# A change to a kernel

A Trainium2 kernel in raw Bass. Each change is traced through the code before it is run; then its result is given, and at the end why.

## The inputs

From the reference program:

~~~python
D_MODEL = 2048
BATCH = 1
SEQ = 256
DEPTH = 1
DEC_BATCH = 8
DEC_SEQ = 1
PAST_LEN = 256
PAGE_SIZE = 128
N_META = 16
SB_HEADS = 16
SB_HEAD_DIM = 64
D_ATTN = SB_HEADS * SB_HEAD_DIM
SB_SCALE = SB_HEAD_DIM ** -0.5
SB_BIAS_INIT = -7.0
Q_BLOCK = 128
D_CONV = D_MODEL // 2
CONV_WIDTH = 31
PEER_HEADS = 8
PEER_N_KEYS = 128
PEER_N_EXPERTS = PEER_N_KEYS * PEER_N_KEYS
PEER_QUERY_DIM = 256
PEER_HALF = PEER_QUERY_DIM // 2
PEER_TOPK = 16
PEER_TOKEN_CHUNK = 128
IN_COLS = 3 * D_ATTN + 2 * D_CONV + 2 * D_MODEL
SPLITS = (D_ATTN, 2 * D_ATTN, 3 * D_ATTN, 3 * D_ATTN + 2 * D_CONV, 3 * D_ATTN + 2 * D_CONV + D_MODEL)
RMS_EPS = 1e-6
LN_EPS = 1e-5
kernel_name = "hybrid_stickbreak_conformer_peer_step"
_drawn_inputs = setup_inputs
def setup_inputs(seed: int = 0) -> dict:
    key = jax.random.key(seed)
    ks = jax.random.split(key, 24)
    n_pages = PAST_LEN // PAGE_SIZE
    n_used = DEC_BATCH * n_pages
    n_pool = n_used + (n_used + 3) // 4
    f32 = jnp.float32
    def nrm(k, shape, scale):
        return jax.random.normal(k, shape, f32) * scale
    page_table = jax.random.permutation(ks[0], n_pool)[:n_used].reshape(DEC_BATCH, n_pages).astype(jnp.int32)
    return {
        'x_prompt': nrm(ks[1], (BATCH, SEQ, D_MODEL), 1.0),
        'x_sample': nrm(ks[2], (DEC_BATCH, DEC_SEQ, D_MODEL), 1.0),
        'cache_k': nrm(ks[3], (DEPTH, n_pool, PAGE_SIZE, SB_HEADS, SB_HEAD_DIM), 1.0),
        'cache_v': nrm(ks[4], (DEPTH, n_pool, PAGE_SIZE, SB_HEADS, SB_HEAD_DIM), 1.0),
        'state_conv': nrm(ks[5], (DEPTH, DEC_BATCH, CONV_WIDTH - 1, D_CONV), 0.5),
        'page_table': page_table,
        'meta_tokens': nrm(ks[6], (N_META, D_MODEL), 1.0),
        'norm_mix_g': 1.0 + nrm(ks[7], (DEPTH, D_MODEL), 0.02),
        'w_in': nrm(ks[8], (DEPTH, D_MODEL, IN_COLS), D_MODEL ** -0.5),
        'sb_bias': SB_BIAS_INIT + nrm(ks[22], (DEPTH, SB_HEADS), 0.1),
        'w_dw': nrm(ks[9], (DEPTH, CONV_WIDTH, D_CONV), CONV_WIDTH ** -0.5),
        'b_dw': nrm(ks[10], (DEPTH, D_CONV), 0.02),
        'conv_ln_g': 1.0 + nrm(ks[11], (DEPTH, D_CONV), 0.02),
        'conv_ln_b': nrm(ks[12], (DEPTH, D_CONV), 0.02),
        'w_branch_attn': nrm(ks[13], (DEPTH, D_ATTN, D_MODEL), D_ATTN ** -0.5),
        'w_branch_conv': nrm(ks[14], (DEPTH, D_CONV, D_MODEL), D_CONV ** -0.5),
        'w_out': nrm(ks[15], (DEPTH, D_MODEL, D_MODEL), D_MODEL ** -0.5),
        'norm_ffn_g': 1.0 + nrm(ks[16], (DEPTH, D_MODEL), 0.02),
        'w_query': nrm(ks[17], (DEPTH, D_MODEL, PEER_HEADS * PEER_QUERY_DIM), D_MODEL ** -0.5),
        'sub_keys': nrm(ks[18], (DEPTH, 2, PEER_N_KEYS, PEER_HALF), PEER_HALF ** -0.5),
        'expert_u': nrm(ks[19], (DEPTH, PEER_N_EXPERTS, D_MODEL), D_MODEL ** -0.5),
        'expert_v': nrm(ks[20], (DEPTH, PEER_N_EXPERTS, D_MODEL), 0.5 * PEER_HEADS ** -0.5),
        'norm_final_g': 1.0 + nrm(ks[21], (D_MODEL,), 0.02),
    }
def setup_inputs(seed=0):
    import zlib
    import numpy as np
    out = dict(_drawn_inputs(seed))
    spreads = {}
    factors = {'cache_k': 3.058,
     'cache_v': 2.873,
     'sb_bias': 8.0,
     'b_dw': 3.749,
     'conv_ln_g': 4.952,
     'conv_ln_b': 5.439,
     'w_branch_attn': 2.854,
     'norm_ffn_g': 4.301,
     'norm_final_g': 2.759}
    for name, (base, spread) in spreads.items():
        noise = np.random.default_rng([zlib.crc32(name.encode()), seed]).standard_normal(out[name].shape)
        drawn = base * np.exp(spread * noise) if base else spread * noise
        out[name] = __import__('jax').numpy.asarray(drawn.astype(out[name].dtype))
    for name, factor in factors.items():
        out[name] = (out[name] * factor).astype(out[name].dtype)
    return out
~~~

## The kernel

This version passes the check below. Parts that the changes do not touch are left out, as marked.

~~~python
from contextlib import ExitStack
import concourse.bass as bass
from concourse import mybir
F32 = mybir.dt.float32
F32R = mybir.dt.float32r
U32 = mybir.dt.uint32
I32 = mybir.dt.int32
ACT = mybir.ActivationFunctionType
ALU = mybir.AluOpType
AX_X = mybir.AxisListType.X
P = 128
D = 2048
KD = D // P
SEQ, DEC, META = 256, 8, 16
LIVE = SEQ + DEC
NT = LIVE + META
HEADS, HD = 16, 64
DA = HEADS * HD
KA = DA // P
DC = 1024
KC = DC // P
TAPS = 31
PAGES = 2
PH, PK = 8, 16
NK = 128
RMS_EPS, LN_EPS = 1e-6, 1e-5
HALF = 8
QT = HALF // 2
RAW, SPLIT = 4, 4
AHEAD = 3
T_IN, T_BR, T_OUT, T_QRY = 72, 16, 16, 16
PAIR_ATT = 24
PAIR_Q, PAIR_V, PAIR_GLU, PAIR_IN = 4, 12, 20, T_IN // 2
PAIR_BR = PAIR_IN + T_BR // 2
PAIR_OUT = PAIR_BR + T_OUT // 2
PAIR_QRY = PAIR_OUT + T_QRY // 2
PAIR_U = PAIR_QRY + NK // 2
HEAD_SPLITS = 28
DEC_PAIRS = 3
SPARE_TILE = 80
GT = 4
TG = 32
TD = LIVE - TG
PARTS = P // TG
TT = 3
NEG_BIG = -3.0e38
MASKED = -1.0e30
def spread(ap, at, count):
    wide = ap.unsqueeze(at)
    shape = list(wide.shape)
    shape[at] = count
    return wide.broadcast_to(shape)
def trunk(nc, *args):
    with ExitStack() as ctx:
        program(nc, ctx, *args)
def program(nc, ctx, weights, xT, gains, u_tiles, expert_v, v_rows, cache_k, cache_v, stateT, page_table, sb_bias,
          w_dwT, conv_vecs, sub_keysT, yT, kvT, conv_p, conv_s):
    at = {}
    base = 16512
    def place(name, offset, shape, dt=F32):
        size = 4
        for n in shape[1:]:
            size *= n
        t = nc.alloc_sbuf_tensor_at(name, shape, dt, offset=base + offset)
        at[name] = -(-(offset + size) // 32) * 32
        return t
# ... lines 67 to 72 stand in the diff
    gain = place("gain", at["iota"], [P, 3, KD])
    bias = place("bias", at["gain"], [P, HEADS])
    eps = place("eps", at["bias"], [P, 2])
    pages = place("pages", at["eps"], [P, DEC * PAGES], I32)
    page_f = place("page_f", at["pages"], [P, DEC * PAGES])
    part = place("part", at["page_f"], [P, 2])
    rows = place("rows", at["part"], [P, DEC * PAGES], I32)
    neg_tri = place("neg_tri", at["rows"], [P, P])
    neg_ones = place("neg_ones", at["neg_tri"], [P, P])
    mask = place("mask", at["neg_ones"], [P, P])
    pen = place("pen", at["mask"], [P, P])
    dw = place("dw", at["pen"], [P, KC, TAPS])
    cvec = place("cvec", at["dw"], [P, 3, KC])
    early = at["cvec"]
    ust = [place(f"ust{b}", at["rows"] + 1056 * b, [P, LIVE]) for b in range(2)]
    sums = place("sums", at["ust1"], [P, 2, TT, PH])
    gch = place("gch", at["sums"], [P, 3, TG])
    gw = place("gw", at["gch"], [P, TG])
    gu = place("gu", at["gw"], [P, TG])
    same = place("same", at["gu"], [P, TG])
    poff = place("poff", at["same"], [P, 2])
    assert at["poff"] <= early
    X = 38400
    assert early <= X
    gates = place("gates", X, [P, 2 * KD, LIVE])
    h2 = [place("h2_hi", X, [P, KD, LIVE], F32R), place("h2_lo", X + 16896, [P, KD, LIVE], F32R)]
    Y = X + 33792
    x = place("x", Y, [P, KD, NT])
    yc = place("yc", at["x"], [P, KC, LIVE])
    attn = place("attn", at["yc"], [P, KA, LIVE])
    qkv = place("qkv", at["attn"], [P, 3 * KA, NT])
    work = place("work", at["qkv"], [P, 4, NT])
    rstd = place("rstd", at["work"], [P, NT])
    root = place("root", at["rstd"], [P, NT])
    tmp = place("tmp", at["root"], [P, NT])
    Z = at["tmp"]
    h = [place("h_hi", Z, [P, KD, NT], F32R), place("h_lo", Z + 17920, [P, KD, NT], F32R)]
    PADC = TAPS - 1
    cv = place("cv", at["h_lo"], [P, KC, PADC + META + SEQ])
    st = place("st", at["cv"], [P, KC * DEC * PADC + PADC])
    sg = place("sg", at["st"], [P, NT])
    stp = place("stp", at["sg"], [P, DEC, PADC])
    stn = place("stn", at["stp"], [P, KC, DEC])
    sqs = place("sqs", Z + 17920, [P, KD, NT])
    qb = [place("qb0", X, [P, DA]), place("qb1", X + 11 * 1056, [P, DA])]
    prod = place("prod", at["qb0"], [P, DA])
    q8 = place("q8", at["qb0"], [DEC, DA])
    zd = place("zd", X + 8 * 1056, [P, DEC, PAGES, HEADS])
    ed = place("ed", at["zd"], [P, DEC, PAGES, HEADS])
    sd = place("sd", at["ed"], [P, DEC, PAGES, HEADS])
    assert at["sd"] <= X + 11 * 1056 and at["qb1"] <= X + 16 * 1056
    ring = place("ring", X + 16 * 1056, [P, 4, DA])
    assert at["ring"] <= Y
    GH = 4
    ZW, ZM = GH * 384, 256
    z = place("z", Y, [P, ZW + ZM])
    e = place("e", at["z"], [P, ZW + ZM])
    vn = place("vn", at["e"], [P, 2, 2, P])
    vb = place("vb", at["vn"], [GH * META, 2, P])
    assert at["vb"] <= at["x"]
    sp_ = place("sp_", at["stn"], [P, ZW + ZM])
    kvbd = place("kvbd", at["sp_"], [P, 2 * KA, GH * META])
    selb = place("selb", at["kvbd"], [P, 7 * META])
    tri16 = place("tri16", at["selb"], [GH * META, GH * META])
    m16 = place("m16", at["tri16"], [GH * META, GH])
    bm4 = place("bm4", at["m16"], [GH * META, HEADS // GH, GH])
    bm = place("bm", at["bm4"], [GH * META, HEADS // GH])
    heads8 = place("heads8", at["bm"], [P, 2, 2, 2])
    sel = place("sel", at["heads8"], [P, 2, 2])
    mk16 = place("mk16", at["sel"], [P, HEADS])
    assert at["mk16"] <= 212800
    epad = place("epad", at["stn"], [P, DEC * PAGES, 32])
    vm = [place("vm0", at["epad"], [P, DA]), place("vm1", at["z"], [P, DA])]
    assert at["vm0"] <= at["sp_"] and at["vm1"] <= at["e"]
    QK = at["attn"]
    at_p = [place("at_hi", QK, [P, KA, LIVE], F32R), place("at_lo", QK + 8448, [P, KA, LIVE], F32R)]
    cv_p = [place("cv_hi", QK + 16896, [P, KC, LIVE], F32R), place("cv_lo", QK + 25344, [P, KC, LIVE], F32R)]
    mx = [place("mx_hi", QK + 33792, [P, KD, LIVE], F32R), place("mx_lo", QK + 50688, [P, KD, LIVE], F32R)]
    t2 = place("t2", at["mx_lo"], [P, 2, LIVE])
    W2 = Y + 110592
    work2 = place("work2", W2, [P, 4, LIVE])
    acc2 = place("acc2", at["work2"], [P, LIVE])
    rstd2 = place("rstd2", at["acc2"], [P, LIVE])
    root2 = place("root2", at["rstd2"], [P, LIVE])
    tmp2 = place("tmp2", at["root2"], [P, LIVE])
    raw2 = [place("raw2_hi", QK, [P, KD, LIVE], F32R), place("raw2_lo", QK + 16896, [P, KD, LIVE], F32R)]
    W = place("W", Y, [P, NK, TD])
    cT = place("cT", at["W"], [P, 2, TD])
    wT = place("wT", at["cT"], [P, 2, TD], F32R)
    lhot = place("lhot", at["wT"], [P, 2, GT, NK], F32R)
    rhot = place("rhot", at["lhot"], [P, 2, GT, 2, NK], F32R)
    urg = place("urg", at["W"], [P, 2, 4, TD])
    gacc = place("gacc", at["urg"], [P, 2, HALF * P])
    gsel = place("gsel", Y, [P, 2, 2, PH * PK])
    scratch = place("scratch", Y, [P, NK * LIVE])
    assert at["gacc"] <= at["scratch"] and at["rhot"] <= at["scratch"]
    Wf = scratch[:]
    spare = SPARE_TILE * LIVE
    offs = [spare]
    def carve(n):
        a = offs[0]
        offs[0] += n
        return Wf[:, a:a + n]
    sc_all = carve(TT * 2 * PH * NK).rearrange("p (t q n) -> p t q n", t=TT, q=2 * PH)
    RT = 2
    sh = carve(RT * 2 * NK).rearrange("p (t q n) -> p t q n", t=RT, q=2)
    shd = carve(2 * NK).rearrange("p (t q n) -> p t q n", t=1, q=2)
    cand = carve(RT * PK * PK).rearrange("p (t a b) -> p t a b", t=RT, a=PK)
    eq = carve(RT * PK * PK).rearrange("p (t a b) -> p t a b", t=RT, a=PK)
    top1 = carve(RT * 2 * PK).rearrange("p (t q k) -> p t q k", t=RT, q=2)
    idx1 = carve(RT * 2 * PK).rearrange("p (t q k) -> p t q k", t=RT, q=2)
    idx1f = carve(RT * 2 * PK).rearrange("p (t q k) -> p t q k", t=RT, q=2)
    top2 = carve(RT * PK).rearrange("p (t k) -> p t k", t=RT)
    pos2 = carve(RT * PK).rearrange("p (t k) -> p t k", t=RT)
    pab = carve(2 * RT * PK).rearrange("p (q t k) -> p q t k", q=2, t=RT)
    pabf = carve(2 * RT * PK).rearrange("p (q t k) -> p q t k", q=2, t=RT)
    mod8 = carve(P)
    assert offs[0] <= NK * LIVE
    qry = Wf[:, 26 * LIVE:28 * LIVE].rearrange("p (q n) -> p q n", q=2)
    skT = Wf[:, 28 * LIVE:28 * LIVE + 2 * NK].rearrange("p (q n) -> p q n", q=2)
    chosen = place("chosen", at["scratch"], [P, 3, TT, PH, PK])
    gidx = place("gidx", at["chosen"], [P, 3, TG], I32)
    assert at["gidx"] <= 212800
    x2 = place("x2", X, [P, KD, LIVE])
    whl = [place(f"whl{s}", at["scratch"] + 1856 * s, [P, 2, TD], F32R) for s in range(2)]
    dist = place("dist", at["scratch"], [P, GT, NK])
    assert at["whl1"] <= at["chosen"] and at["dist"] <= at["scratch"] + 8 * TT * PH * PK
    fin = place("fin", at["x2"], [P, 4, LIVE])
    fin_r = place("fin_r", at["fin"], [P, 4, LIVE])
    half_sum = place("half_sum", at["x2"], [P, HALF, LIVE])
    assert at["half_sum"] <= at["fin_r"]
    gat = [place(f"gat{b}", at["fin_r"] + 4096 * b, [P, HALF * P]) for b in range(2)]
    assert at["gat1"] <= Y
    ps = ctx.enter_context(nc.psum_tensor("ps", [P, 8, 512], F32))
    u_dram = nc.dram_tensor("u_spill", [NK, P, LIVE], F32, kind="Internal").ap()
    u_rows = u_dram.rearrange("n p (t o) -> (n p t) o", o=1)
    g_dram = nc.dram_tensor("g_spill", [TG, 3, PH * PK], F32, kind="Internal").ap()
    q_dram = nc.dram_tensor("q_spill", [DEC, DA], F32, kind="Internal").ap()
    x2_dram = nc.dram_tensor("x2_spill", [P, KD, LIVE], F32, kind="Internal").ap()
    def sem(name):
        return ctx.enter_context(nc.semaphore(name))
    raw_in = [sem(f"raw_in{s}") for s in range(RAW)]
    hi_done, lo_done, mm_done = sem("hi_done"), sem("lo_done"), sem("mm_done")
    tile_free = [sem("tile_free0"), sem("tile_free1")]
    vec_step = sem("vec_step")
    act_step = sem("act_step")
    steps = {"vec": 0, "act": 0}
    def vchain(ins):
        steps["vec"] += 1
        ins.then_inc(vec_step, 1)
    def vwait(dve):
        dve.wait_ge(vec_step, steps["vec"])
    a_halves = weights
    def load_half(sp, c, s, src):
# ... lines 227 to 243 stand in the diff
        pe.wait_ge(hi_done, q0 + k + 2 * RAW + 1)
        for j in range(QT):
            a = hi[k % SPLIT][:, j]
            pe.matmul(out, a, rhs[0][:, first + j, 0:n], start=start and j == 0, stop=False)
            pe.matmul(out, a, rhs[1][:, first + j, 0:n], start=False, stop=False)
        pe.wait_ge(lo_done, q0 + k + 2 * RAW + 1)
        for j in range(QT):
            m = pe.matmul(out, lo[k % SPLIT][:, j], rhs[0][:, first + j, 0:n], start=False,
                          stop=stop and j == QT - 1)
        m.then_inc(mm_done, 1)
    def pe_tile(pe, i, b, rhs, n, bank=None):
        for r in range(4):
            quarter_products(pe, 8 * i, 4 * b + r, ps[:, b if bank is None else bank, 0:n], rhs, QT * r, n,
                             r == 0, r == 3)
    def pe_pairs(pe, first, last, rhs, n):
        with pe.Fori(first, last) as i:
            for b in range(2):
                pe.wait_ge(tile_free[b], i + 1)
                pe_tile(pe, i, b, rhs, n)
    def four(split, eng, i, b):
        for k in range(4 * b + AHEAD, 4 * b + AHEAD + 4):
            split(eng, 8 * i, k)
    def act_pairs(act, first, last, even, odd):
        with act.Fori(first, last) as i:
            for b, read in ((0, even), (1, odd)):
                four(split_hi, act, i, b)
                if read:
                    tile_done(act, i, b)
                    read(i)
    sq_ready, sq_used, sum_ready, root_ready = sem("sq_ready"), sem("sq_used"), sem("sum_ready"), sem("root_ready")
    norm_ready, norm_hi, norm_lo = sem("norm_ready"), sem("norm_hi"), sem("norm_lo")
    CALL = (None, 0, KC, KC + KD)
    CALL_N = KD
    def pool_sum(pool, total, slots, j, call, n):
        pool.wait_ge(sq_ready, call + j + 1)
        if j >= 2:
            pool.wait_ge(sq_used, call + j)
        nc.gpsimd.tensor_tensor(total[:, 0:n], slots[:, 0, 0:n] if j == 1 else total[:, 0:n], slots[:, j % 4, 0:n],
                                ALU.add).then_inc(sq_used, 2 if j == 1 else 1)
    def pe_sum(pe, total, call, tiles, n):
        pe.wait_ge(sq_used, call + tiles)
        pe.matmul(ps[:, 7, 0:n], ones[:], total[:, 0:n], start=True, stop=True).then_inc(sum_ready, 1)
    def act_root(act, rt, nth, dim, e, n, at_bank=7):
        act.wait_ge(sum_ready, nth)
        nc.scalar.activation(rt[:, 0:n], ps[:, at_bank, 0:n], ACT.Sqrt, bias=eps[:, e:e + 1],
                             scale=1.0 / dim).then_inc(root_ready, 1)
    def dve_rstd(dve, n, rt, rs, tp, nth, dim, e, at_bank=7):
        dve.wait_ge(root_ready, nth)
        vchain(nc.vector.reciprocal(rs[:, 0:n], rt[:, 0:n]))
        vwait(dve)
        vchain(nc.vector.tensor_scalar(rt[:, 0:n], ps[:, at_bank, 0:n], 1.0 / dim, eps[:, e:e + 1], ALU.mult, ALU.add))
        vchain(nc.vector.tensor_tensor(tp[:, 0:n], rs[:, 0:n], rs[:, 0:n], ALU.mult))
        vwait(dve)
        vchain(nc.vector.tensor_tensor(tp[:, 0:n], tp[:, 0:n], rt[:, 0:n], ALU.mult))
        vwait(dve)
        vchain(nc.vector.tensor_scalar(tp[:, 0:n], tp[:, 0:n], -0.5, 1.5, ALU.mult, ALU.add))
        vwait(dve)
        vchain(nc.vector.tensor_tensor(rs[:, 0:n], rs[:, 0:n], tp[:, 0:n], ALU.mult))
        vwait(dve)
    def norm_scaled(src, slots, s, j, g, rs, n):
        nc.vector.scalar_tensor_tensor(out=slots[:, s, 0:n], in0=src[:, j, 0:n],
                                       scalar=gain[:, g, j:j + 1] if isinstance(j, int) else gain[:, g, bass.ds(j, 1)],
                                       in1=rs[:, 0:n], op0=ALU.mult, op1=ALU.mult).then_inc(norm_ready, 1)
    def norm_hi_part(act, parts, slots, s, j, count, n):
        act.wait_ge(norm_ready, count + 1)
        nc.scalar.copy(parts[0][:, j, 0:n], slots[:, s, 0:n]).then_inc(norm_hi, 1)
    def norm_lo_part(dve, parts, slots, s, j, count, n):
        dve.wait_ge(norm_hi, count + 1)
        nc.vector.tensor_tensor(parts[1][:, j, 0:n], slots[:, s, 0:n], parts[0][:, j, 0:n].bitcast(F32),
                                ALU.subtract).then_inc(norm_lo, 1)
    def pe_tile_follow(pe, i, b, rhs, n, ready, count):
        for r in range(4):
            pe.wait_ge(ready, count + QT * (r + 1))
            quarter_products(pe, 8 * i, 4 * b + r, ps[:, b, 0:n], rhs, QT * r, n, r == 0, r == 3)
    x_in = [sem(f"x_in{c}") for c in range(4)]
    gain_in, vec_in, const_ready = sem("gain_in"), sem("vec_in"), sem("const_ready")
    raw_h_hi, raw_h_lo = sem("raw_h_hi"), sem("raw_h_lo")
    fill0, glu_done = sem("fill0"), sem("glu_done")
    x_sq, x_sum, st_free, st_new = sem("x_sq"), sem("x_sum"), sem("st_free"), sem("st_new")
    rows_ready, part_ready, out_done, kv_done = sem("rows_ready"), sem("part_ready"), sem("out_done"), sem("kv_done")
# ... lines 324 to 362 left out
    with nc.Block() as block:
        @block.sync
        def _(sp):
            sp.dma_start(gain[:], gains).then_inc(gain_in, 16)
            for c in range(4):
                sp.dma_start(x[:, QT * c:QT * c + QT], xT[:, QT * c:QT * c + QT]).then_inc(x_in[c], 16)
                sp.dma_start(raw[:, c].rearrange("p a b -> p (a b)"), a_halves[c]).then_inc(raw_in[c], 16)
# ... lines 370 to 372 left out
            def stream(first, last):
                with sp.Fori(first, last) as i:
                    for s in range(RAW):
# ... lines 376 to 389 left out
        def _(pool):
# ... lines 391 to 395 left out
            nc.gpsimd.memset(ident[:], 0.0).then_inc(const_ready, 1)
# ... lines 397 to 403 left out
            nc.gpsimd.affine_select(out=ident[:], in_=ident[:], compare_op=ALU.not_equal, fill=1.0, base=0,
# ... lines 405 to 474 left out
        def _(act):
            act.sem_inc(hi_done, 2 * RAW)
# ... lines 477 to 481 left out
            for c in range(4):
                act.wait_ge(x_in[c], 16)
                for j in range(QT * c, QT * c + QT):
# ... lines 485 to 489 left out
            def copy_out(b):
                def f(i):
                    nc.scalar.copy(qkv[:, 2 * i + b, :], ps[:, b, 0:NT]).then_inc(tile_free[b], 1)
# ... lines 493 to 496 left out
            def gate_out(i, b):
                nc.scalar.copy(gates[:, 2 * (i - PAIR_GLU) + b, :], ps[:, b, 0:LIVE]).then_inc(tile_free[b], 1)
# ... lines 499 to 569 left out
            for g in range(NG):
# ... lines 571 to 595 left out
                if g == NG - 1:
# ... lines 597 to 601 left out
                    nc.scalar.copy(at_p[0][:, 0:KA // 2], attn[:, 0:KA // 2]).then_inc(at_hi, 1)
# ... lines 603 to 605 left out
        def _(pe):
            pe.sem_inc(o_done, 1)
            pe.sem_inc(mm_done, SPLIT)
# ... lines 609 to 615 left out
            for j in range(QT):
                m = pe.matmul(ps[:, 7, 0:NT], ones[:], sqs[:, j, :], start=j == 0, stop=j == QT - 1)
# ... lines 618 to 626 left out
            for j in range(KA):
                m = pe.transpose(ps[0:DEC, 2 + j // 4, P * (j % 4):P * (j % 4) + P], qkv[:, j, SEQ:LIVE], ident[:])
# ... lines 629 to 637 left out
            def values(g):
                pe.wait_ge(o_done, g + 1)
                for blk in range(2):
                    for j in range(2):
                        m = pe.transpose(ps[:, 5, P * (2 * blk + j):P * (2 * blk + j) + P], qkv[:, 2 * KA + 2 * g + j, P * blk:P * blk + P],
                                         ident[:])
                m.then_inc(vt_ready, 1)
                for j in range(2):
                    pe.transpose(ps[0:GH * META, 7, ZM + P * j:ZM + P * j + P], kvbd[:, KA + 2 * g + j, :],
                                 ident[:])
# ... lines 648 to 742 left out
        def _(dve):
            dve.sem_inc(lo_done, 2 * RAW)
            dve.sem_inc(glu_done, 1)
            dve.wait_ge(gain_in, 16)
            for c in range(4):
                dve.wait_ge(x_in[c], 16)
                for j in range(QT * c, QT * c + QT):
                    dve.wait_ge(raw_h_hi, j + 1)
                    nc.vector.scalar_tensor_tensor(out=h2[1][:, j, :], in0=x[:, j, 0:LIVE], scalar=gain[:, 0, j:j + 1],
                                                   in1=h2[0][:, j, :].bitcast(F32), op0=ALU.mult,
                                                   op1=ALU.subtract).then_inc(raw_h_lo, 1)
# ... lines 754 to 761 left out
            def add_squares(into, more, squares, sums):
# ... lines 763 to 765 left out
                nc.vector.tensor_tensor(sqs[:, into:into + QT, :], sqs[:, into:into + QT, :],
                                        sqs[:, more:more + QT, :], ALU.add).then_inc(x_sum, 1)
            four(split_lo, dve, 0, 0)
            add_squares(0, QT, 2 * QT, 0)
            for t in range(1, 2 * PAIR_Q):
                for k in range(4):
                    step = 4 * (t - 2) + k
                    split_lo(dve, 8 * (t // 2), 4 * (t % 2) + AHEAD + k)
                    if t == 1 and k == 1:
                        add_squares(2 * QT, 3 * QT, KD, 0)
                    if t == 1 and k == 2:
                        add_squares(0, 2 * QT, KD, 2)
# ... lines 778 to 803 left out
            nc.vector.tensor_reduce(heads8[:].rearrange("p w g c -> p (w g c)"),
                                    ident[:].rearrange("p (b h) -> p b h", h=HEADS), AX_X, ALU.add)\
                .then_inc(pick_done, 1)
            nc.vector.tensor_reduce(mk16[:], ident[:].rearrange("p (b h) -> p h b", h=HEADS), AX_X, ALU.add)\
# ... lines 808 to 943 left out
            for t in range(GATE_TILES):
# ... lines 945 to 988 left out
                if t == GATE_TILES - 3:
                    dve.wait_ge(at_hi, 1)
                    nc.vector.tensor_tensor(at_p[1][:, 0:KA // 2], attn[:, 0:KA // 2],
                                            at_p[0][:, 0:KA // 2].bitcast(F32), ALU.subtract).then_inc(at_lo, 1)
# ... lines 993 to 1002 left out
    with nc.Block() as block:
        @block.sync
        def _(sp):
            sp.dma_start(x[:], xT).then_inc(x_back, 16)
            def stream(first, last):
                with sp.Fori(first, last) as i:
                    for s in range(RAW):
# ... lines 1010 to 1017 left out
            for s in range(RAW):
# ... lines 1019 to 1041 left out
        def _(act):
            js = slice(KA // 2, KA)
            nc.scalar.copy(at_p[0][:, js], attn[:, js]).then_inc(at_hi, 1)
# ... lines 1045 to 1048 left out
            for m in range(32):
# ... lines 1050 to 1067 left out
                if m in (23, 25):
                    js = slice(KC // 2 * ((m - 23) // 2), KC // 2 * ((m - 23) // 2 + 1))
                    act.wait_ge(silu_done, KC)
                    nc.scalar.copy(cv_p[0][:, js], yc[:, js]).then_inc(cv_hi, 1)
            with act.Fori(PAIR_CV, PAIR_BR) as i:
                for b in range(2):
# ... lines 1074 to 1076 left out
                    nc.scalar.copy(mx[0][:, bass.ds(2 * n, 2), :], gates[:, bass.ds(2 * n, 2), :]).then_inc(mx_hi, 1)
# ... lines 1078 to 1102 left out
        def _(pe):
            def branch_tile(i, b, rhs):
                for r in range(4):
                    quarter_products(pe, 8 * i, 4 * b + r, ps[:, 2 * b + r // 2, 0:LIVE], rhs,
                                     QT * (r % 2), LIVE, r % 2 == 0, r % 2 == 1)
            for n in range(8):
                i, b = PAIR_IN + n // 2, n % 2
                pe.wait_ge(tile_free[b], i + 1)
                if n == 0:
                    for r in range(4):
                        pe.wait_ge(at_lo, min(r + 1, 2))
                        quarter_products(pe, 8 * i, r, ps[:, r // 2, 0:LIVE], at_p, QT * (r % 2), LIVE,
# ... lines 1115 to 1143 left out
            def query_tile(i, b):
                pe.wait_ge(tile_free[b], i + 1)
                for r in range(4):
                    if r == 2:
                        scores(i if b else i - 1, 1 - b)
                    quarter_products(pe, 8 * i, 4 * b + r, ps[:, b, 0:LIVE], raw2, QT * r, LIVE, r == 0, r == 3)
# ... lines 1150 to 1155 left out
        def _(dve):
            js = slice(KA // 2, KA)
            dve.wait_ge(at_hi, 2)
            nc.vector.tensor_tensor(at_p[1][:, js], attn[:, js], at_p[0][:, js].bitcast(F32),
                                    ALU.subtract).then_inc(at_lo, 1)
            for m in range(32):
# ... lines 1162 to 1175 left out
                if m in (24, 26):
                    js = slice(KC // 2 * ((m - 24) // 2), KC // 2 * ((m - 24) // 2 + 1))
                    dve.wait_ge(cv_hi, (m - 24) // 2 + 1)
                    nc.vector.tensor_tensor(cv_p[1][:, js], yc[:, js], cv_p[0][:, js].bitcast(F32),
                                            ALU.subtract).then_inc(cv_lo, 1)
# ... lines 1181 to 1189 left out
            with dve.Fori(PAIR_CV, PAIR_BR) as i:
                for b in range(2):
# ... lines 1192 to 1201 left out
                    nc.vector.tensor_tensor(mx[1][:, bass.ds(2 * n, 2), :], gates[:, bass.ds(2 * n, 2), :],
                                            mx[0][:, bass.ds(2 * n, 2), :].bitcast(F32), ALU.subtract)\
                        .then_inc(mx_lo, 2)
            dve.wait_ge(x_back, 16)
            with dve.Fori(PAIR_BR, PAIR_OUT) as i:
                for b in range(2):
# ... lines 1208 to 1216 left out
                    nc.vector.scalar_tensor_tensor(out=raw2[1][:, t, :], in0=x[:, t, 0:LIVE],
                                                   scalar=gain[:, 1, bass.ds(t, 1)],
                                                   in1=raw2[0][:, t, :].bitcast(F32), op0=ALU.mult,
                                                   op1=ALU.subtract).then_inc(raw2_lo, 1)
# ... lines 1221 to 1269 left out
    PAIR_H = PAIR_QRY + DEC_PAIRS
# ... lines 1271 to 1320 left out
    with nc.Block() as block:
        @block.sync
        def _(sp):
            def u_tiles_in(first, last):
                with sp.Fori(first, last) as i:
                    for s in range(RAW):
# ... lines 1327 to 1346 left out
            for s in range(RAW):
# ... lines 1348 to 1352 left out
            def stream(first, last):
                with sp.Fori(first, last) as i:
                    for s in range(RAW):
# ... lines 1356 to 1366 left out
            with sp.Fori(1, NK // 8 - 1) as i:
                for h in range(2):
                    for s in range(RAW):
# ... lines 1370 to 1374 left out
            with sp.Fori(0, NK // 4) as i:
                for s in range(RAW):
# ... lines 1377 to 1382 left out
        def _(pool):
# ... lines 1384 to 1399 left out
            pool.wait_ge(mm_done, 2 * C0 + SPLIT)
# ... lines 1401 to 1406 left out
        def _(act):
# ... lines 1408 to 1422 left out
            def w_part(c, p, i, k):
                if p == 0 and not (isinstance(i, int) and i == NK // 8 - 1 and k == 8):
                    act.wait_ge(w_mul, 2 * i + k // 4 + 1)
                act.wait_ge(mm_done, 2 * C0 + 2 * c + 2)
                nc.scalar.copy(whl[k % 2][:, 0], W[:, chunk(i, k), :]).then_inc(whi_done, 1)
# ... lines 1428 to 1463 left out
            def after_pass(p):
                if p == 0:
                    for n, m in enumerate((1, 0, 3, 2)):
                        act.wait_ge(mm_done, 2 * C0 + 2 * NK + SPLIT - 1 + n // 2)
                        if n % 2:
                            act.wait_ge(acc_hi, m + 1)
                        nc.scalar.copy(half_sum[:, 2 * m:2 * m + 2, :],
# ... lines 1471 to 1483 left out
            for m in range(4):
                act.wait_ge(acc_done, 4 + m + 1)
                nc.scalar.square(half_sum[:, 2 * m:2 * m + 2, :], x2[:, HALF + 2 * m:HALF + 2 * m + 2, :]).then_inc(fin_sq, 1)
            act_root(act, fin_r[:, 0], 4, D, 0, LIVE, bank(0))
            act.wait_ge(fin_sq, HALF + 4)
            for j in range(HALF, KD):
                scaled(j)
        @block.vector
        def _(dve):
# ... lines 1493 to 1496 left out
            def lo_next(q0, n=1):
                for _ in range(n):
                    split_lo(dve, q0, AHEAD + seen["split"])
                    seen["split"] += 1
            def top16(rows, tiles, scores, out, q0, base):
# ... lines 1502 to 1504 left out
                def best8(dst, idx, src):
                    lo_next(q0)
                    step(nc.vector.max(dst, src))
                    lo_next(q0)
# ... lines 1509 to 1519 left out
                lo_next(q0)
# ... lines 1521 to 1526 left out
                for t in range(tiles):
                    part_, v, ix = cand[rows, t].rearrange("p a b -> p (a b)"), top2[rows, t], pos2[rows, t]
                    lo_next(q0)
# ... lines 1530 to 1534 left out
                    lo_next(q0)
# ... lines 1536 to 1538 left out
                lo_next(q0)
# ... lines 1540 to 1548 left out
                for q in range(2):
                    lo_next(q0)
# ... lines 1551 to 1553 left out
                    lo_next(q0)
                    after()
                    step(nc.vector.tensor_tensor(m, m, spread(idx1f[rows, ts, q, :], 2, PK), ALU.mult))
                    lo_next(q0)
# ... lines 1558 to 1560 left out
            q0 = 8 * PAIR_QRY
            lo_next(q0)
            dve.wait_ge(shd_in, 16 * PH)
            dve.wait_ge(rows_zero, 1)
            top16(slice(0, DROWS), 1, shd, lambda q: chosen[0:DROWS, q, 2:3, 0:1, :], q0, 0)
            assert seen["split"] <= 8 * DEC_PAIRS
            lo_next(q0, 8 * DEC_PAIRS - seen["split"])
            DEC_STEPS = seen["steps"]
            seen["steps"] = 0
            for hd in range(PH):
                if hd % 2 == 0:
                    q0 = 8 * PAIR_H + HEAD_SPLITS * hd
# ... lines 1573 to 1577 left out
                top16(slice(0, P), RT, sh, lambda q: chosen[:, q, 0:RT, hd:hd + 1, :], q0, base)
                lo_next(q0, HEAD_SPLITS * (hd % 2 + 1) - seen["split"])
            sc = chosen[:, 2]
            def soft_first():
                nc.vector.tensor_copy(sums[:, 0], sc[:, :, :, 0]).then_inc(soft, 1)
                dve.wait_ge(soft, 1)
                nc.vector.tensor_tensor(sc, sc, spread(sums[:, 0], 3, PK), ALU.subtract).then_inc(soft, 1)
# ... lines 1585 to 1591 left out
            def transposed():
# ... lines 1593 to 1597 left out
                nc.vector.tensor_tensor(wT[:, 1], ps[:, 4, 0:TD], wT[:, 0].bitcast(F32), ALU.subtract).then_inc(ch_done, 1)
                dve.wait_ge(ch_done, 4)
            def sel_from_choices():
                nc.vector.tensor_scalar(poff[:, 0:1], part[:, 0:1], float(TD - 104), None, ALU.add).then_inc(sel_made, 1)
                nc.vector.tensor_tensor(mod8.rearrange("p (h t) -> p h t", t=DEC),
                                        ident[:].rearrange("p (h t) -> p h t", t=DEC),
# ... lines 1604 to 1619 left out
                nc.vector.tensor_reduce(same[:], ident[:].rearrange("p (r t) -> p t r", t=TG), AX_X, ALU.add)
# ... lines 1621 to 1645 left out
            def w_part(c, p, i, k):
                dve.wait_ge(whi_done, c + 1)
                dve.wait_ge(mm_done, 2 * C0 + 2 * c + 2)
                nc.vector.tensor_tensor(whl[k % 2][:, 1], W[:, chunk(i, k), :], whl[k % 2][:, 0].bitcast(F32),
                                        ALU.subtract).then_inc(wlo_done, 1)
# ... lines 1651 to 1656 left out
            def between(p, i, k):
# ... lines 1658 to 1685 left out
                elif isinstance(i, int) and i == LATE + 1 and k == 3:
                    dve.wait_ge(fin_sq, HALF)
                    nc.vector.tensor_reduce(ust[0][:], half_sum[:].rearrange("p j t -> p t j"), AX_X, ALU.add)\
                        .then_inc(half_total, 1)
            def after_pass(p):
                if p == 0:
                    dve.wait_ge(x2_in, 16 * KD)
                def hi_part(m):
                    a = HALF * p + 2 * m
                    nc.vector.tensor_tensor(x2[:, a:a + 2, 0:TD], x2[:, a:a + 2, 0:TD], ps[:, bank(2 * m):bank(2 * m) + 2, 0:TD],
                                            ALU.add).then_inc(acc_hi, 1)
                def lo_part(m):
                    a = HALF * p + 2 * m
# ... lines 1699 to 1701 left out
                for m in (0, 2):
                    dve.wait_ge(mm_done, 2 * C0 + 2 * NK * (p + 1) + SPLIT - 1 + m // 2)
# ... lines 1704 to 1745 left out
            for q in range(4):
                dve.wait_ge(fin_gain, HALF if q < 2 else KD if q == 3 else KD - 4)
# ... lines 1748 to 1750 left out
        def _(pe):
# ... lines 1752 to 1755 left out
            for t, n in ((0, P), (1, TD - P)):
                for q in range(3):
                    m = pe.transpose(ps[:, 2 + q, P * t:P * t + n],
                                     chosen[0:n, q, t].rearrange("p h k -> p (h k)"), ident[0:n, 0:n])
# ... lines 1760 to 1769 left out
            with pe.Fori(0, GP) as p:
                i = p + PAIR_G
                for c in range(2):
                    pe.wait_ge(tile_free[c], i + 1)
                    for r in range(4):
                        quarter_products(pe, 8 * i, 4 * c + r, ps[:, c, 0:LIVE], h2, QT * r, LIVE, r == 0, r == 3)
# ... lines 1776 to 1778 left out
            def f(c, k, start, stop, again=False):
                pe.wait_ge(wlo_done, c + 1)
                for r in range(2):
                    pe.wait_ge(hi_done, 2 * C0 + 2 * c + r + 2 * RAW + 1)
                    a, b = hi[(2 * k + r) % SPLIT], lo[(2 * k + r) % SPLIT]
                    for j in range(QT):
                        if again and j % 2 == 0:
                            pe.wait_ge(acc_hi, (QT * r + j) // 2 + 1)
# ... lines 1787 to 1789 left out
                        pe.matmul(ps[:, bank(QT * r + j), 0:2 * TD], a[:, j], whl[k % 2][:].rearrange("p a n -> p (a n)"),
                                  start=start, stop=False, skip_group_check=True)
                    pe.wait_ge(lo_done, 2 * C0 + 2 * c + r + 2 * RAW + 1)
                    for j in range(QT):
                        m = pe.matmul(ps[:, bank(QT * r + j), 0:TD], b[:, j], whl[k % 2][:, 0], start=False, stop=stop,
                                      skip_group_check=True)
                    m.then_inc(mm_done, 1)
            pe.wait_ge(g_used, GROUPS + 2)
            for p in range(2):
# ... lines 1799 to 1803 left out
                for k in range(4):
                    if k == 3:
                        pe.wait_ge(gat_used, TG * (p + 1) + 1)
                        for j in range(HALF):
# ... lines 1808 to 1813 left out
            for j in range(HALF):
                pe.wait_ge(fin_sq, HALF + j // 2 + 1)
                m = pe.matmul(ps[:, bank(0), 0:LIVE], ones[:], half_sum[:, j, :], start=False, stop=j == HALF - 1)
# ... lines 1817 to 1830 left out
def kernel(**inputs):
# ... lines 1832 to 1834 left out
    def tiles(w):
        k, c = w.shape
        return w.reshape(k // (HALF * P), HALF, P, c // P, P).transpose(3, 0, 2, 1, 4)
# ... lines 1838 to 1850 left out
    u = a["expert_u"][0].reshape(NK, NK, 2, HALF, P).transpose(1, 2, 4, 3, 0)
    arrays = {
        "weights": weights.reshape(-1, P, HALF * P),
        "xT": columns(tokens).transpose(0, 2, 1),
        "gains": columns(np.stack([a["norm_mix_g"][0], a["norm_ffn_g"][0], a["norm_final_g"]])),
        "u_tiles": u.reshape(-1, P, HALF * P),
# ... lines 1857 to 1877 left out
~~~

## The check

Each version is built for the chip and then run in the instruction-level simulator with its race detector on. The run must end, and the outputs must be finite and agree with the reference within bounds. A version can fail by a data race, a semaphore race, a deadlock, NaN or inf, wrong values, a read of memory that it has not written, or a refusal by the build. The simulator fills memory that was never written with NaN and refuses most reads of bytes that still belong to an earlier tile.

## Change 1, to the kernel above

~~~diff
--- before.py
+++ after.py
@@ -67,6 +67,8 @@
     raw = place("raw", 0, [P, RAW, HALF, P])
     hi = [place(f"hi{s}", at["raw"] + 2048 * s, [P, QT, P], F32R) for s in range(SPLIT)]
     lo = [place(f"lo{s}", at["hi3"] + 2048 * s, [P, QT, P], F32R) for s in range(SPLIT)]
+    hi_half = [place(f"hi_half{s}", at["raw"] + 4096 * s, [P, HALF, P], F32R) for s in range(2)]
+    lo_half = [place(f"lo_half{s}", at["hi3"] + 4096 * s, [P, HALF, P], F32R) for s in range(2)]
     ident = place("ident", at["lo3"], [P, P])
     ones = place("ones", at["ident"], [P, P])
     iota = place("iota", at["ones"], [P, P])
@@ -227,17 +229,17 @@
         sp.wait_ge(hi_done, 2 * c + 2)
         sp.wait_ge(lo_done, 2 * c + 2)
         sp.dma_start(raw[:, s].rearrange("p a b -> p (a b)"), src).then_inc(raw_in[s], 16)
-    def raw_quarter(k):
-        return raw[:, k // 2 % RAW, QT * (k % 2):QT * (k % 2) + QT]
     def split_hi(act, q0, k):
-        act.wait_ge(raw_in[k // 2 % RAW], 2 * q0 + 16 * (k // (2 * RAW)) + 16)
-        act.wait_ge(mm_done, q0 + k + 1)
-        nc.scalar.copy(hi[k % SPLIT][:], raw_quarter(k)).then_inc(hi_done, 1)
+        if k % 2:
+            act.wait_ge(raw_in[k // 2 % RAW], 2 * q0 + 16 * (k // (2 * RAW)) + 16)
+            act.wait_ge(mm_done, q0 + k + 1)
+            nc.scalar.copy(hi_half[k // 2 % 2][:], raw[:, k // 2 % RAW]).then_inc(hi_done, 2)
     def split_lo(dve, q0, k):
-        dve.wait_ge(hi_done, q0 + k + 2 * RAW + 1)
-        dve.wait_ge(mm_done, q0 + k + 1)
-        nc.vector.tensor_tensor(lo[k % SPLIT][:], raw_quarter(k), hi[k % SPLIT][:].bitcast(F32),
-                                ALU.subtract).then_inc(lo_done, 1)
+        if k % 2:
+            dve.wait_ge(hi_done, q0 + k + 2 * RAW + 1)
+            dve.wait_ge(mm_done, q0 + k + 1)
+            nc.vector.tensor_tensor(lo_half[k // 2 % 2][:], raw[:, k // 2 % RAW], hi_half[k // 2 % 2][:].bitcast(F32),
+                                    ALU.subtract).then_inc(lo_done, 2)
     def tile_done(eng, i, b):
         eng.wait_ge(mm_done, 8 * i + 4 * b + 4 + SPLIT)
     def quarter_products(pe, q0, k, out, rhs, first, n, start, stop):
~~~

### Trace

1. The diff, hunk by hunk.
 - Hunk 1 adds `hi_half0/1` at `at["raw"] + 4096*s` and `lo_half0/1` at `at["hi3"] + 4096*s`, each `[P, 8, 128]` F32R, over the bytes of `hi0..3` and `lo0..3`.
 - Hunk 2 removes `raw_quarter`. `split_hi` and `split_lo` do nothing for even `k`; for odd `k` they handle a whole `raw` slot and increment `hi_done` or `lo_done` by 2.
 - Semaphores touched: `raw_in`, `mm_done`, `hi_done`, `lo_done`. No PSUM bank is touched.

2. Addresses. `raw` is 4·8·128·4 = 16384 bytes per partition. `hi0..3` lie at 16384, 18432, 20480 and 22528. `hi_half0` covers 16384 to 20480, which is `hi0` and `hi1`; `hi_half1` covers `hi2` and `hi3`. `at["hi3"]` is 24576, so `lo_half0` covers 24576 to 28672 (`lo0`, `lo1`) and `lo_half1` covers `lo2`, `lo3`, ending at 32768 = `at["lo3"]`. The new names alter no existing `at` entry, so `ident` does not move and the space used is unchanged.

3. Does the half copy put each quarter where PE looks? For k = 1: `k // 2 % 2` = 0 and raw slot 0; rows 0..3 go to `hi0`, rows 4..7 to `hi1`. PE reads `hi[k % SPLIT]` for quarters 0 and 1. For k = 3: half buffer 1, raw slot 1, giving `hi2` and `hi3`. For k = 5: buffer 0, raw slot 2, giving `hi0`, `hi1`, and 4 % 4 = 0, 5 % 4 = 1. For k = 9: slot 4 % 4 = 0, buffer 0. The mapping agrees with the old `QT * (k % 2)` slicing, and the shapes on both sides are `[P, 8, 128]`.

4. Operand legality. ScalarE copies SBUF F32 into SBUF F32R, and VectorE subtracts F32 inputs into F32R, as the per-quarter forms did, now with 1024 elements per partition. All operands start at partition 0, so both SBUF inputs of the subtraction start in one quadrant. An engine increment of 2 is an ordinary increment count, printed also in `.then_inc(mx_lo, 2)`. The values are rounded into F32R before PE reads those bytes, under the alias names.

5. Counts. `act.sem_inc(hi_done, 2 * RAW)` starts `hi_done` at 8. After k = 1 it is 10; PE asks 9 for quarter 0 and 10 for quarter 1. After k = 3 it is 12; PE asks 11 and 12. In general, after odd k it is q0+k+9, which is what `split_lo` asks. `lo_done` steps the same way. No value leaves an even quarter admitted early, because the jump goes from 8 to 10 at completion.

6. Can a half be overwritten while PE still reads its first quarter? `mm_done` starts at `SPLIT` = 4. For k = 5 the wait is `mm_done >= 6`, so two quarters, 0 and 1, have completed; those are the readers of `hi0`, `hi1`. For k = 7 the wait is 8: quarters 0 to 3 done, covering `hi2`, `hi3`. The odd wait is the stronger of the pair, so the skipped even wait is implied. VectorE's read of `hi` is covered too: quarter k−4 on PE waited for its `lo_done`, which follows that read. The Trainium skill says matmuls complete in program order, so the count names the earliest quarters.

7. Raw reuse. `load_half` waits for `hi_done` and `lo_done >= 2 * c + 2`. For c = 4 that is 10, reached when half 0 has been copied and subtracted. For c = 5 it is 12, after half 1. The `raw_in` threshold for k = 9 is 16·1+16 = 32, the second fill of slot 0; quarters k−1 and k always share slot and threshold, so dropping the even wait loses nothing.

8. Does dropping the even step create a cycle? PE at even quarter k now needs the half made by call k+1, which asks for quarters up to k−3. PE is in order and has finished those before k, so the pair itself does not lock. What remains is work placed between an even call and the next odd call.
 - In `four`, b = 0 calls 3, 4, 5, 6: halves at 3 and 5. Then `tile_done` waits 8i+8, quarters 0..3, all supplied. b = 1 calls 7, 8, 9, 10: halves at 7 and 9, then quarters 4..7. Quarter 10 is quarter 2 of the next pair, whose q0 is 8 larger; its call k = 3 supplies quarters 2 and 3. The loop carry agrees.
 - Start: with three quarters ahead, calls 0, 1, 2 make only half 0; quarter 2 arrives with call 3. The prologue calls themselves are left out.

9. Query tiles: at `r == 2` PE runs `scores` for the previous tile, needing that tile's evacuation. Before evacuating tile b, splits through 4b+5 are made, while PE needs only 4b+4 and 4b+5 before `scores`. The lost look-ahead quarter 4b+6 lies after it, so no cycle follows here.

10. The top-16 stretch calls `split_lo(dve, q0, AHEAD + seen["split"])` with integer k. The decode part makes 24 calls, k = 3..26; the last, even, is skipped. Quarter 26 from `PAIR_QRY` is quarter 2 of `PAIR_H`, and the head loop's first call is k = 3 there, supplying it. Each head pair adds 2·28 = 56, a multiple of 8, so parity and slot numbering hold. The final pair ends at k = 58, again an even remainder carried forward.

11. Weighted passes: `f` waits both quarters of chunk c and reads `hi[(2*k + r) % SPLIT]`. Chunk c is exactly one half. `after_pass` waits `2*C0 + 2*NK + SPLIT - 1`, the first quarter of the last chunk; that chunk's half has to be split before the wait. The exact calls are left out, but with a look-ahead of three, reduced to two at worst, the half for quarter 2NK−1 precedes the pass end. The even total leaves no unpaired last quarter.

12. `raw_quarter` has no other printed user. Parity tests need Python integers, and the old `k // 2 % RAW` list indexing already needed them.

13. Weighing: no printed line gives a race, an undersupplied wait or a cycle. The riskiest new access is `hi_half[k // 2 % 2]` overwriting two slots in one instruction, closed by `act.wait_ge(mm_done, q0 + k + 1)` at odd k. The remaining doubt is the left-out call sites between an even and an odd split. The forecast is a pass.

Verdict before the run: it passes the check (chance of passing: 88 in 100).

### Result

The version read memory that it had not written, or went out of bounds.

~~~text
RuntimeError: Attempt to read data for sbuf tensor hi0_50 (id: 7) accessed memory that's potentially conflicting with
  - hi_half0_58 (line 64, 
~~~

## Trying a fix

The message refuses a read of `hi0_50` (id 7), because its bytes conflict with `hi_half0_58`. The 64 belongs to that second tensor: it is the `alloc_sbuf_tensor_at` line in `place`. The rest of the list is cut. Change 1 allocated `hi_half0` over the 4096 bytes of `hi0` and `hi1`, and its copy in `split_hi` writes only under the new name. PE then reads `hi[k % SPLIT][:, j]`, so the bytes belong to `hi_half0` whatever the semaphores say. `f` reads the same lists, and `lo0..3` over `lo_half0/1` have the same slip. Writer and readers must share one tensor. Making `hi` and `lo` slices of the halves, where they are defined, serves every reader and keeps the one-instruction splits.

~~~diff
--- before.py
+++ after.py
@@ -66,9 +66,9 @@
         return t
     raw = place("raw", 0, [P, RAW, HALF, P])
-    hi = [place(f"hi{s}", at["raw"] + 2048 * s, [P, QT, P], F32R) for s in range(SPLIT)]
-    lo = [place(f"lo{s}", at["hi3"] + 2048 * s, [P, QT, P], F32R) for s in range(SPLIT)]
     hi_half = [place(f"hi_half{s}", at["raw"] + 4096 * s, [P, HALF, P], F32R) for s in range(2)]
-    lo_half = [place(f"lo_half{s}", at["hi3"] + 4096 * s, [P, HALF, P], F32R) for s in range(2)]
-    ident = place("ident", at["lo3"], [P, P])
+    lo_half = [place(f"lo_half{s}", at["hi_half1"] + 4096 * s, [P, HALF, P], F32R) for s in range(2)]
+    hi = [hi_half[s // 2][:, QT * (s % 2):QT * (s % 2) + QT] for s in range(SPLIT)]
+    lo = [lo_half[s // 2][:, QT * (s % 2):QT * (s % 2) + QT] for s in range(SPLIT)]
+    ident = place("ident", at["lo_half1"], [P, P])
     ones = place("ones", at["ident"], [P, P])
     iota = place("iota", at["ones"], [P, P])
~~~

ScalarE, VectorE and PE now name the same four tensors, so no read meets bytes of another name. `hi_half1` ends at 24576 and `lo_half1` at 32768, so `ident` and all later offsets stay. Slices of slices are already indexed this way for `Wf`. The risks are a left-out use of `at["hi3"]` or `at["lo3"]`, and a cycle at a left-out call site that the refused read hid. Both look unlikely beside the closed fault. Chance of passing: 84 in 100.

The patched version passed the check.

The pass confirms that `hi` and `lo` as slices of the halves clear the refusal, and that neither a lost `at` entry nor a cycle showed; the patched version was not run on a chip. The patch only quiets the check: addresses, waits and instructions are those of the failing version. It gives up nothing of the one-instruction split. The `lo` line is mended too, though no run tested it alone.

## Why change 1 failed

The rule is the check's: it refuses most reads of bytes that still belong to another tile, and it goes by the tensor through which the bytes were written. Before the change, each quarter was written and read through the same `hi[k % SPLIT]` or `lo[k % SPLIT]`.

By the addresses and waits in the code, PE would fetch the same bytes in the same order on a chip, so only the checker objects; the repair satisfies its ownership rule rather than altering data flow. The chip case is not run.

The trace in hindsight. Step 2 found the overlap, "`hi_half0` covers 16384 to 20480, which is `hi0` and `hi1`", and treated it as harmless because no `at` entry moved. Step 4 closed the matter with "before PE reads those bytes, under the alias names" and took such a read as legal, which is the false step. It was assumed that equal addresses make one tensor.

Listing the writers of `hi0` after the diff would have given none among the printed lines: `split_hi` was its only printed writer and now writes `hi_half`. Other places in `program` overlap tensors too, such as `h2` over `gates`, but there the printed write of `h2[1]` and the printed reads of `h2` go through the same tensors; the other producers of `h2` are left out.

Step 13 named overwriting as the riskiest access and did not weigh the alias. The address and semaphore counts in steps 2, 5 and 6 recount correctly, and the patched version passed with them unchanged.

To carry over. When a change lays a new tensor over an existing one and moves only the writes to it, check that every read uses the name that was written, because this simulator goes by the tensor and not only by the address.
